# A change to a kernel

A Trainium2 kernel in Tile. Each change is traced through the code before it is run; then its result is given, and at the end why.

## The inputs

From the reference program:

~~~python
D_MODEL = 1024
BATCH = 1
SEQ = 1024
DEPTH = 1
CHUNK = 64
MIX_WIDTH = D_MODEL
ATT_WIDTH = MIX_WIDTH // 2
GMLP_WIDTH = MIX_WIDTH - ATT_WIDTH
ATT_HEAD_DIM = 64
ATT_VDIM = 2 * ATT_HEAD_DIM
ATT_HEADS = ATT_WIDTH // ATT_VDIM
Q_BLOCK = 128
GMLP_BLOCK = 128
GMLP_GROUPS = 4
GMLP_GROUP_DIM = GMLP_WIDTH // GMLP_GROUPS
IN_WIDTH = 3 * ATT_WIDTH + 2 * GMLP_WIDTH
PEER_HEADS = 8
PEER_KEYS = 128
PEER_EXPERTS = PEER_KEYS * PEER_KEYS
PEER_TOPK = 16
PEER_QDIM = 256
PEER_HALF = PEER_QDIM // 2
PEER_TOKEN_BLOCK = 128
EPS = 1e-6
kernel_name = 'hybrid_diffattn_gmlp_peer_block'
_drawn_inputs = setup_inputs
def setup_inputs(seed: int = 0) -> dict:
    key = jax.random.key(seed)
    ks = jax.random.split(key, 20)
    f32 = jnp.float32
    nrm = lambda k, shp, sc: jax.random.normal(k, shp, f32) * sc
    return {
        'x': nrm(ks[0], (BATCH, SEQ, D_MODEL), 1.0),
        'w_in': nrm(ks[1], (DEPTH, D_MODEL, IN_WIDTH), D_MODEL ** -0.5),
        'lam_q1': nrm(ks[2], (DEPTH, ATT_HEAD_DIM), 0.1),
        'lam_k1': nrm(ks[3], (DEPTH, ATT_HEAD_DIM), 0.1),
        'lam_q2': nrm(ks[4], (DEPTH, ATT_HEAD_DIM), 0.1),
        'lam_k2': nrm(ks[5], (DEPTH, ATT_HEAD_DIM), 0.1),
        'g_subln': 1.0 + nrm(ks[6], (DEPTH, ATT_VDIM), 0.02),
        'w_s': nrm(ks[7], (DEPTH, GMLP_GROUPS, GMLP_BLOCK, GMLP_BLOCK), GMLP_BLOCK ** -0.5),
        'b_s': 1.0 + nrm(ks[8], (DEPTH, GMLP_GROUPS, GMLP_BLOCK), 0.02),
        'g_gv': 1.0 + nrm(ks[9], (DEPTH, GMLP_WIDTH), 0.02),
        'g_gout': 1.0 + nrm(ks[10], (DEPTH, GMLP_WIDTH), 0.02),
        'w_out': nrm(ks[11], (DEPTH, MIX_WIDTH, D_MODEL), MIX_WIDTH ** -0.5),
        'g_mix': 1.0 + nrm(ks[12], (DEPTH, D_MODEL), 0.02),
        'g_ffn': 1.0 + nrm(ks[13], (DEPTH, D_MODEL), 0.02),
        'peer_wq': nrm(ks[14], (DEPTH, D_MODEL, PEER_HEADS * PEER_QDIM), D_MODEL ** -0.5),
        'peer_keys': nrm(ks[15], (DEPTH, PEER_HEADS, 2, PEER_KEYS, PEER_HALF), PEER_HALF ** -0.5),
        'peer_wu': nrm(ks[16], (DEPTH, PEER_EXPERTS, D_MODEL), D_MODEL ** -0.5),
        'peer_wv': nrm(ks[17], (DEPTH, PEER_EXPERTS, D_MODEL), PEER_HEADS ** -0.5),
        'g_final': 1.0 + nrm(ks[18], (D_MODEL,), 0.02),
    }
def setup_inputs(seed=0):
    import zlib
    import numpy as np
    out = dict(_drawn_inputs(seed))
    spreads = {}
    factors = {'g_subln': 10.582,
     'b_s': 26.703,
     'g_gv': 21.018,
     'g_gout': 8.636,
     'g_ffn': 8.732,
     'g_final': 8.42}
    for name, (base, spread) in spreads.items():
        noise = np.random.default_rng([zlib.crc32(name.encode()), seed]).standard_normal(out[name].shape)
        drawn = base * np.exp(spread * noise) if base else spread * noise
        out[name] = __import__('jax').numpy.asarray(drawn.astype(out[name].dtype))
    for name, factor in factors.items():
        out[name] = (out[name] * factor).astype(out[name].dtype)
    return out
~~~

## The kernel

This version passes the check below. Parts that the changes do not touch are left out, as marked.

~~~python
import concourse.bass as bass
import concourse.tile as tile
from concourse import mybir
from concourse.masks import make_identity
F32 = mybir.dt.float32
F32R = mybir.dt.float32r
BF16 = mybir.dt.bfloat16
I32 = mybir.dt.int32
U32 = mybir.dt.uint32
AF = mybir.ActivationFunctionType
ALU = mybir.AluOpType
AX = mybir.AxisListType
PSUM = bass.MemoryType.PSUM
DRAM = bass.MemoryType.DRAM
P = 128
D = 1024
NT = 1024
NB = NT // P
DC = D // P
HD = 64
NH = 4
PH = 8
K = 16
EPS = 1e-6
SLOPES = [2.0 ** (-8.0 * (h + 1) / NH) for h in range(NH)]
# ... lines 26 to 31 stand in the diff
    from contextlib import ExitStack
    with ExitStack() as ctx:
        E = ctx.enter_context
# ... lines 35 to 89 stand in the diff
            t = sm.tile([P, 8], F32, name=name + "_t", tag="rs_t")[:, :n]
            dve.tensor_scalar(v, ms, inv, EPS, ALU.mult, ALU.add)
            dve.tensor_scalar(t.bitcast(I32), v.bitcast(I32), 1, None, ALU.logical_shift_right)
            dve.tensor_scalar(y.bitcast(I32), t.bitcast(I32), -1, 0x5F3759DF, ALU.mult, ALU.add)
            for _ in range(3):
                dve.scalar_tensor_tensor(t, y, -0.5, y, op0=ALU.mult, op1=ALU.mult)
                dve.tensor_tensor(t, t, v, ALU.mult)
                dve.scalar_tensor_tensor(y, t, 1.5, y, op0=ALU.add, op1=ALU.mult)
# ... lines 98 to 152 stand in the diff
                    jk = f1.tile([P, D], BF16, name=f"jk_{b}", tag="oh")
# ... lines 154 to 160 stand in the diff
                    for dc in range(DC):
# ... lines 162 to 170 stand in the diff
                            if c == 0:
                                for h in range(NH):
                                    hs = slice(h * P, (h + 1) * P)
                                    dve.tensor_scalar(t[:, hs], ps[b][:, hs], rs[b], HD ** -0.5 / SLOPES[h], ALU.mult, ALU.mult)
                                qT[b] = f4.tile([P, NH, P], F32, name=f"qT{b}", tag="qT")
# ... lines 176 to 186 stand in the diff
                            u[b] = f4.tile([P, 512], F32, name=f"u{b}", tag="u")
                            act.activation(u[b], ps[b], AF.Gelu_apprx_tanh, scale=rs[b])
# ... lines 189 to 196 stand in the diff
                    sq = f1.tile([P, 512], F32, name=f"sq{b}", tag="sq")
                    sq3 = sq.rearrange("p (a b) -> p a b", a=4)
                    m4 = sm.tile([P, 4], F32, name=f"m4{b}", tag="m4")
                    dve.tensor_tensor(sq, gv, gv, ALU.mult)
                    dve.tensor_reduce(m4, sq3, axis=AX.X, op=ALU.add)
                    r4 = rsqrt(m4, 4, 1.0 / P, f"rg{b}")
                    dve.tensor_tensor(gv3, gv3, r4.unsqueeze(2).to_broadcast([P, 4, P]), ALU.mult)
                    dve.tensor_tensor(gv, gv, ggv_r, ALU.mult)
                    pg = smp.tile([P, 512], F32, name=f"pg{b}", tag="smp")
                    y = mix[:, 512:1024]
                    for g in range(4):
                        pe.matmul(pg[:, g * P:(g + 1) * P], wsT[:, g, :], gv[:, g * P:(g + 1) * P], start=True, stop=True)
                    for g in range(4):
                        gs = slice(g * P, (g + 1) * P)
                        dve.scalar_tensor_tensor(y[:, gs], pg[:, gs], bsT[:, g:g + 1], u[b][:, gs], op0=ALU.add, op1=ALU.mult)
                    y3 = y.rearrange("p (a b) -> p a b", a=4)
                    dve.tensor_tensor(sq, y, y, ALU.mult)
                    m4b = sm.tile([P, 4], F32, name=f"m4b{b}", tag="m4")
                    dve.tensor_reduce(m4b, sq3, axis=AX.X, op=ALU.add)
                    r4b = rsqrt(m4b, 4, 1.0 / P, f"ry{b}")
# ... lines 217 to 242 stand in the diff
                            for j in range(kn):
                                pe.transpose(pt[:, j * P:(j + 1) * P], pm[0][:, (k0 + j) * P:(k0 + j + 1) * P], ident)
                            aT = f2.tile([P, 512], F32, name=f"aT{b}_{h}_{k0}", tag="qk")
                            act.activation(aT[:, :kn * P], pt[:, :kn * P], AF.Copy)
                            for j in range(kn):
                                pe.matmul(o_ps[:, h * P:(h + 1) * P], aT[:, j * P:(j + 1) * P],
# ... lines 249 to 262 stand in the diff
                    for fc in range(DC):
# ... lines 264 to 272 stand in the diff
                        sp.dma_start(t, d["x"][b * P:(b + 1) * P, cs])
# ... lines 274 to 281 stand in the diff
                    for hf in range(2):
                        act.activation(xs[:, hf * 512:(hf + 1) * 512], x1[b, hf], AF.Square, accum_out=ms2[:, hf:hf + 1])
                    dve.tensor_tensor(ms, ms2[:, 0:1], ms2[:, 1:2], ALU.add)
                    rs2_t[b] = sel.tile([P, 1], F32, name=f"rs2_{b}", tag="rs2")
# ... lines 286 to 296 stand in the diff
                        kt = f2.tile([P, 4, P], F32, name=f"kt{c}", tag="qk")
                        sp.dma_start(kt, d["keys"][:, c * 4:(c + 1) * 4, :])
                        wk_r = {}
                        for dq in range(DC // 2):
                            wq = wp.tile([P, 4, 256], F32, name=f"wq{c}_{dq}", tag="wraw")
                            sp.dma_start(wq, d["w_q"][:, c * 4:(c + 1) * 4, dq * 256:(dq + 1) * 256])
                            wr = wp.tile([P, 2, 512], F32, name=f"wk{c}_{dq}", tag="wraw")
                            for j in range(2):
                                pk = smp.tile([P, 512], F32, name=f"pk{c}_{dq}_{j}", tag="smp")
                                for q in range(4):
                                    pe.matmul(pk[:, q * P:(q + 1) * P], wq[:, q, j * P:(j + 1) * P], kt[:, q, :],
                                              start=True, stop=True)
                                act.activation(wr[:, j, :], pk, AF.Copy)
                            sp.dma_start(wk_d[c][dq], wr)
# ... lines 311 to 327 stand in the diff
                            s_ = ps[b][:, q * P:(q + 1) * P]
                            v_, i_ = vals[b][:, h, hf, :], idxs[b][:, h, hf, :]
                            rep = sm.tile([P, P], F32, name=f"rep{b}_{c}_{q}", tag="rep")
                            dve.max(v_[:, 0:8], s_)
                            dve.max_index(i_[:, 0:8], v_[:, 0:8], s_)
                            dve.match_replace(rep, v_[:, 0:8], s_, -3e38)
                            dve.max(v_[:, 8:16], rep)
                            dve.max_index(i_[:, 8:16], v_[:, 8:16], rep)
# ... lines 336 to 342 stand in the diff
            cand = f1.tile([P, PH, 64], F32, name=f"cand{b}", tag="cand")
            dve.tensor_tensor(cand[:, :, 0:16], v1[:, :, 0:1].to_broadcast([P, PH, 16]), v2, ALU.add)
            for (i0, i1, j1, o) in ((1, 4, 8, 16), (4, 8, 4, 40)):
                ni = i1 - i0
                dve.tensor_tensor(cand[:, :, o:o + ni * j1].rearrange("p h (i j) -> p h i j", i=ni),
                                  v1[:, :, i0:i1].unsqueeze(3).to_broadcast([P, PH, ni, j1]),
                                  v2[:, :, 0:j1].unsqueeze(2).to_broadcast([P, PH, ni, j1]), ALU.add)
            dve.tensor_tensor(cand[:, :, 56:64], v1[:, :, 8:16], v2[:, :, 0:1].to_broadcast([P, PH, 8]), ALU.add)
            best = f1.tile([P, PH, K], F32, name=f"best{b}", tag="best")
            pos = f1.tile([P, PH, K], U32, name=f"pos{b}", tag="pos")
            for h in range(PH):
                c_ = cand[:, h, :]
                dve.max(best[:, h, 0:8], c_)
                dve.max_index(pos[:, h, 0:8], best[:, h, 0:8], c_)
                rep = sm.tile([P, P], F32, name=f"rc{b}_{h}", tag="rep")[:, :64]
                dve.match_replace(rep, best[:, h, 0:8], c_, -3e38)
# ... lines 359 to 371 stand in the diff
            for s_ in starts:
                dve.scalar_tensor_tensor(ii, pf, float(s_), ii, op0=ALU.is_ge, op1=ALU.add)
            dve.scalar_tensor_tensor(jj, m16, -8.0, pf, op0=ALU.mult, op1=ALU.add)
# ... lines 375 to 381 stand in the diff
            dve.tensor_scalar(t, ii, 3.0, -24.0, ALU.mult, ALU.add)
            dve.tensor_tensor(t, t, m56, ALU.mult)
            dve.tensor_tensor(jj, jj, t, ALU.add)
            idb = f1.tile([P, PH, 2, K], BF16, name=f"idb{b}", tag="idb")
            dve.tensor_copy(idb, idxs)
            got = []
            for w, (nm, src) in enumerate((("i", ii), ("j", jj))):
                oh = f1.tile([P, PH, K, K], BF16, name=f"oh{nm}{b}", tag="oh")
                s3 = src.rearrange("p (h k) -> p h k", h=PH)
# ... lines 391 to 401 stand in the diff
            act.activation(g, g, AF.Exp)
            zs = sm.tile([P, PH], F32, name=f"zs{b}", tag="zs")
# ... lines 404 to 441 stand in the diff
    def chunked(a):
        return c(a.reshape(-1, P, a.shape[-1]).transpose(1, 0, 2))
# ... lines 444 to 449 stand in the diff
    r["g_ffn"] = c(i["g_ffn"][0].reshape(DC, P).T)
    r["g_ffn_row"] = c(i["g_ffn"][0])
    r["g_final"] = c(i["g_final"])
    r["g_gv"] = c(i["g_gv"][0])
    r["g_subln"] = c(i["g_subln"][0].reshape(P, 1))
    r["g_gout"] = c(i["g_gout"][0].reshape(4, P).T)
    r["b_s"] = c(i["b_s"][0].T)
    r["lam"] = np.concatenate([i["lam_q1"][0], i["lam_k1"][0], i["lam_q2"][0], i["lam_k2"][0]])
    r["w_s"] = c(i["w_s"][0].transpose(2, 0, 1))
    r["w_q"] = c(i["peer_wq"][0].T.reshape(16, P, D).transpose(1, 0, 2))
# ... lines 460 to 465 stand in the diff
    import concourse.bacc as _bacc
    import concourse.tile as _tile
    from concourse import mybir as _mybir
    from concourse.bass_utils import run_bass_kernel_spmd as _run
    nc = _bacc.Bacc("TRN2", target_bir_lowering=False, num_devices=1)
    arrays, d = {}, {}
    for name, a in _layouts(inputs).items():
        arrays[f"in_{name}_dram"] = a
        d[name] = nc.dram_tensor(f"in_{name}_dram", a.shape, _mybir.dt.from_np(a.dtype), kind="ExternalInput").ap()
    d["out"] = nc.dram_tensor("out_0_dram", (NT, D), _mybir.dt.from_np(_np.dtype("float32")), kind="ExternalOutput").ap()
# ... lines 476 to 479 left out
~~~

## The check

Each version is built for the chip and then run in the instruction-level simulator with its race detector on. The run must end, and the outputs must be finite and agree with the reference within bounds. A version can fail by a data race, a semaphore race, a deadlock, NaN or inf, wrong values, a read of memory that it has not written, or a refusal by the build. The simulator fills memory that was never written with NaN and refuses most reads of bytes that still belong to an earlier tile. Tile gives a tile its slot at its first write; tiles of one tag take their slots in the order in which the code first writes them, while other ready work may be reordered; a deadlock over slots is found when the kernel is built. The race detector takes semaphore waits and drains, with what follows from them, as order. Queue order serves between TensorE's matmuls and transposes, except in the row-tile case below; on another engine it does not order a compute instruction's write after an earlier compute instruction's read, whatever the distance. It also counts as data races, when nothing orders them, two engines on one PSUM bank and 32-partition quadrant, reads included; two matmuls from different row tiles of one tiling mode into one bank and quadrant; and two Pool instructions in which different Q7 cores both read or both write the same 16 partitions, the cores being counted from each operand's start partition. A wait on an engine's compute instruction covers its earlier compute instructions. Most reads of SBUF or PSUM bytes last written under another tensor's name are refused, padding included.

## Change 1, to the kernel above

~~~diff
--- before.py
+++ after.py
@@ -26,6 +26,13 @@
 LAM_INIT = 0.2
 NEG = -1e30
 PASSES = [[0], [1, 2, 3], [4, 5, 6, 7]]
+GATHER = [0, 1, 2, 3]
+DENSE = [4, 5, 6, 7]
+ND = len(DENSE)
+TD = ND * P
+TB = 32
+GRP = 4
+POOL_LO = 0
 def peer_block(tc, d):
     nc = tc.nc
     dve, act, pe, pool, sp = nc.vector, nc.scalar, nc.tensor, nc.gpsimd, nc.sync
@@ -35,55 +42,36 @@
         cp = E(tc.tile_pool(name="consts", bufs=1))
         dram = E(tc.tile_pool(name="scratch", bufs=1, space=DRAM))
         sm = E(tc.tile_pool(name="small", bufs=4))
-        gat = E(tc.tile_pool(name="gather", bufs=4))
-        gacc = E(tc.tile_pool(name="gacc", bufs=2))
+        gat = E(tc.tile_pool(name="gather", bufs=5))
         gxn = E(tc.tile_pool(name="gxn", bufs=1))
-        sel = E(tc.tile_pool(name="sel", bufs=NB))
-        big = E(tc.tile_pool(name="big", bufs=3, space=PSUM))
+        sel = E(tc.tile_pool(name="sel", bufs=6))
+        tpool = E(tc.tile_pool(name="tp", bufs=1))
+        accp = E(tc.tile_pool(name="accp", bufs=4, space=PSUM))
         smp = E(tc.tile_pool(name="smp", bufs=2, space=PSUM))
+        vpsp = E(tc.tile_pool(name="vpsp", bufs=1, space=PSUM))
         ident = cp.tile([P, P], F32, name="ident")
         make_identity(nc, ident)
-        def col(name, n):
-            t = cp.tile([P, n], F32, name="c_" + name)
+        def col(pool_, name, n):
+            t = pool_.tile([P, n], F32, name="c_" + name)
             sp.dma_start(t, d[name])
             return t
-        gmix = col("g_mix", DC)
-        gffn = col("g_ffn", DC)
-        gsub = col("g_subln", 1)
-        ggout = col("g_gout", 4)
-        bsT = col("b_s", 4)
-        def row(name, n):
-            t = cp.tile([P, n], F32, name="r_" + name)
+        def row(pool_, name, n):
+            t = pool_.tile([P, n], F32, name="r_" + name)
             sp.dma_start(t, d[name].partition_broadcast(P))
             return t
-        ggv_r = row("g_gv", 512)
-        lamv = row("lam", 4 * HD)
-        wsT = cp.tile([P, 4, P], F32, name="wsT")
-        sp.dma_start(wsT, d["w_s"])
-        pool.affine_select(out=wsT, in_=wsT, compare_op=ALU.is_ge, fill=0.0, base=0,
-                           pattern=[[0, 4], [1, P]], channel_multiplier=-1)
-        wo_sc = cp.tile([P, DC], F32, name="wo_sc")
-        dve.tensor_scalar(wo_sc[:, 0:4], gsub[:, 0:1].to_broadcast([P, 4]), 1.0 - LAM_INIT, None, ALU.mult)
-        dve.tensor_copy(wo_sc[:, 4:8], ggout)
-        base_i = gat.tile([P, NT], I32, name="base_i", tag="gat")
-        base = cp.tile([P, NT], F32, name="base")
-        pool.iota(base_i, pattern=[[1, NT]], base=-(NT - P), channel_multiplier=-1)
-        dve.tensor_copy(base, base_i)
-        dve.scalar_tensor_tensor(base, base, -1.0, base, op0=ALU.mult, op1=ALU.min)
-        dve.memset(base[0:64, NT - 64:NT], NEG)
-        io_i = cp.tile([P, K], I32, name="io_i")
+        gffn = col(cp, "g_ffn", DC)
+        io_i = cp.tile([P, P], I32, name="io_i")
+        iota = cp.tile([P, P], F32, name="iota")
         iota16 = cp.tile([P, K], BF16, name="iota16")
-        pool.iota(io_i, pattern=[[1, K]], base=0, channel_multiplier=0)
-        dve.tensor_copy(iota16, io_i)
-        lj = cp.tile([P, HD], F32, name="lj")
-        ls = cp.tile([P, 2], F32, name="ls")
-        for i in range(2):
-            dve.tensor_tensor(lj, lamv[:, i * 128:i * 128 + 64], lamv[:, i * 128 + 64:i * 128 + 128], ALU.mult)
-            dve.tensor_reduce(ls[:, i:i + 1], lj, axis=AX.X, op=ALU.add)
-        le = cp.tile([P, 2], F32, name="le")
-        act.activation(le, ls, AF.Exp)
-        neglam = cp.tile([P, 1], F32, name="neglam")
-        dve.scalar_tensor_tensor(neglam, le[:, 1:2], -LAM_INIT, le[:, 0:1], op0=ALU.add, op1=ALU.subtract)
+        pool.iota(io_i, pattern=[[1, P]], base=0, channel_multiplier=0)
+        dve.tensor_copy(iota, io_i)
+        dve.tensor_copy(iota16, io_i[:, 0:K])
+        NZ = 3
+        zt = []
+        for i in range(NZ):
+            z = cp.tile([P, 4, 2, 63], F32, name=f"z{i}")
+            pool.memset(z, 0.0)
+            zt.append(z)
         def rsqrt(ms, n, inv, name):
             v = sm.tile([P, 8], F32, name=name + "_v", tag="rs_v")[:, :n]
             y = sm.tile([P, 8], F32, name=name + "_y", tag="rs_y")[:, :n]
@@ -98,55 +86,83 @@
             return y
         x1_d = [dram.tile([P, D], F32, name=f"x1_{b}") for b in range(NB)]
         wk_d = [[dram.tile([P, 2, 512], F32, name=f"wk_{c}_{q}") for q in range(DC // 2)] for c in range(4)]
-        idx_t = {}
-        g_t = {}
+        gd = [dram.tile([P, P, TB], F32, name=f"gd_{i}") for i in range(TD // TB)]
+        sel_t = {}
         rs2_t = {}
+        xd = {}
         def front():
             fs = ExitStack()
             E2 = fs.enter_context
             kv = E2(tc.tile_pool(name="kv", bufs=1))
-            tpool = E2(tc.tile_pool(name="tp", bufs=4))
             wp = E2(tc.tile_pool(name="wp", bufs=3))
             ws = E2(tc.tile_pool(name="ws", bufs=3))
             f1 = E2(tc.tile_pool(name="f1", bufs=1))
             f2 = E2(tc.tile_pool(name="f2", bufs=2))
             f3 = E2(tc.tile_pool(name="f3", bufs=3))
             f4 = E2(tc.tile_pool(name="f4", bufs=4))
-            kT = [kv.tile([P, NH, P], F32, name=f"kT{b}") for b in range(NB)]
+            gmix = col(kv, "g_mix", DC)
+            gsub = col(kv, "g_subln", 1)
+            ggout = col(kv, "g_gout", 4)
+            bsT = col(kv, "b_s", 4)
+            ggv_r = row(kv, "g_gv", 512)
+            lamv = gat.tile([P, 4 * HD], F32, name="lamv", tag="gat")
+            sp.dma_start(lamv, d["lam"].partition_broadcast(P))
+            wsT = kv.tile([P, 4, P], F32, name="wsT")
+            sp.dma_start(wsT, d["w_s"])
+            pool.affine_select(out=wsT, in_=wsT, compare_op=ALU.is_ge, fill=0.0, base=0,
+                               pattern=[[0, 4], [1, P]], channel_multiplier=-1)
+            wo_sc = kv.tile([P, DC], F32, name="wo_sc")
+            dve.tensor_scalar(wo_sc[:, 0:4], gsub[:, 0:1].to_broadcast([P, 4]), 1.0 - LAM_INIT, None, ALU.mult)
+            dve.tensor_copy(wo_sc[:, 4:8], ggout)
+            base_i = gat.tile([P, NT], I32, name="base_i", tag="gat")
+            base = kv.tile([P, NT], F32, name="base")
+            pool.iota(base_i, pattern=[[1, NT]], base=-(NT - P), channel_multiplier=-1)
+            dve.tensor_copy(base, base_i)
+            dve.scalar_tensor_tensor(base, base, -1.0, base, op0=ALU.mult, op1=ALU.min)
+            dve.memset(base[0:64, NT - 64:NT], NEG)
+            lj = kv.tile([P, HD], F32, name="lj")
+            ls = kv.tile([P, 2], F32, name="ls")
+            for i in range(2):
+                dve.tensor_tensor(lj, lamv[:, i * 128:i * 128 + 64], lamv[:, i * 128 + 64:i * 128 + 128], ALU.mult)
+                dve.tensor_reduce(ls[:, i:i + 1], lj, axis=AX.X, op=ALU.add)
+            le = kv.tile([P, 2], F32, name="le")
+            act.activation(le, ls, AF.Exp)
+            neglam = kv.tile([P, 1], F32, name="neglam")
+            dve.scalar_tensor_tensor(neglam, le[:, 1:2], -LAM_INIT, le[:, 0:1], op0=ALU.add, op1=ALU.subtract)
+            kT = kv.tile([P, NH, NT], F32, name="kT")
             vv = [kv.tile([P, 512], F32, name=f"v{b}") for b in range(NB)]
-            def split_w(src, sc, name):
+            def split_w(src, name):
                 hi = ws.tile([P, 512], F32R, name=name + "h", tag="wh")
                 lo = ws.tile([P, 512], F32R, name=name + "l", tag="wl")
-                act.activation(hi, src, AF.Copy, scale=sc)
-                dve.scalar_tensor_tensor(lo, src, sc, hi, op0=ALU.mult, op1=ALU.subtract)
+                act.activation(hi, src, AF.Copy)
+                dve.tensor_tensor(lo, src, hi, ALU.subtract)
                 return hi, lo
             def mm3(ps, sh, sl, wh, wl, first, last):
                 pe.matmul(ps, sh, wh, start=first, stop=False)
                 pe.matmul(ps, sh, wl, start=False, stop=False)
                 pe.matmul(ps, sl, wh, start=False, stop=last)
-            def transpose_split(src, scale, name):
-                hi = tpool.tile([P, DC, P], F32R, name=name + "h", tag="th")
-                lo = tpool.tile([P, DC, P], F32R, name=name + "l", tag="tl")
+            def transpose_split(src, sc, hi, lo, i, name):
+                ts_ = slice(i * P, (i + 1) * P)
                 for q in range(2):
                     pt = smp.tile([P, 512], F32, name=f"{name}p{q}", tag="smp")
                     for j in range(4):
                         pe.transpose(pt[:, j * P:(j + 1) * P], src[:, (q * 4 + j) * P:(q * 4 + j + 1) * P], ident)
-                    h_, l_ = hi[:, q * 4:q * 4 + 4, :], lo[:, q * 4:q * 4 + 4, :]
-                    pt3 = pt.rearrange("p (a b) -> p a b", a=4)
-                    act.activation(h_, pt3, AF.Copy)
-                    dve.tensor_tensor(l_, pt3, h_, ALU.subtract)
-                return hi, lo
+                    for j in range(4):
+                        c = q * 4 + j
+                        pj = pt[:, j * P:(j + 1) * P]
+                        act.activation(hi[:, c, ts_], pj, AF.Copy, scale=sc[:, c:c + 1])
+                        dve.scalar_tensor_tensor(lo[:, c, ts_], pj, sc[:, c:c + 1], hi[:, c, ts_],
+                                                 op0=ALU.mult, op1=ALU.subtract)
+            def pair(nb, name):
+                return [tpool.tile([P, DC, nb * P], F32R, name=name + x, tag="t" + x) for x in "hl"]
             def banks(blocks, name):
-                r = {}
-                for i, b in enumerate(blocks):
-                    if i % 2 == 0:
-                        t = big.tile([P, 2, 512], F32, name=f"{name}_{b}", tag="big")
-                    r[b] = t[:, i % 2, :]
-                return r
+                return {b: accp.tile([P, 512], F32, name=f"{name}_{b}", tag="acc") for b in blocks}
             for pi, blocks in enumerate(PASSES):
                 nbk = len(blocks)
-                xT, rs = {}, {}
-                for b in blocks:
+                rs = {}
+                at = {b: slice(i * P, (i + 1) * P) for i, b in enumerate(blocks)}
+                xT = pair(nbk, f"xT{pi}")
+                for i, b in enumerate(blocks):
                     xt = f2.tile([P, D], F32, name=f"x_{b}", tag="x4k")
                     sp.dma_start(xt, d["x"][b * P:(b + 1) * P, :])
                     ms = sm.tile([P, 1], F32, name=f"ms_{b}", tag="ms")
@@ -154,7 +170,13 @@
                     act.activation(jk, xt, AF.Square, accum_out=ms)
                     rs[b] = f4.tile([P, 1], F32, name=f"rs_{b}", tag="rs")
                     dve.tensor_copy(rs[b], rsqrt(ms, 1, 1.0 / D, f"rx{b}"))
-                    xT[b] = transpose_split(xt, None, f"xT{b}")
+                    xc = f2.tile([P, DC, P], F32, name=f"xc_{b}", tag="x4k")
+                    sp.dma_start(xc, d["xT"][:, :, b * P:(b + 1) * P])
+                    for c in range(DC):
+                        h_ = xT[0][:, c, at[b]]
+                        act.activation(h_, xc[:, c, :], AF.Copy, scale=gmix[:, c:c + 1])
+                        dve.scalar_tensor_tensor(xT[1][:, c, at[b]], xc[:, c, :], gmix[:, c:c + 1], h_,
+                                                 op0=ALU.mult, op1=ALU.subtract)
                 qT, gvn, u = {}, {}, {}
                 for c in range(5):
                     ps = banks(blocks, f"win{c}")
@@ -162,9 +184,9 @@
                         if dc % 2 == 0:
                             wr = wp.tile([P, 2, 512], F32, name=f"wi_{pi}_{c}_{dc}", tag="wraw")
                             sp.dma_start(wr, d["w_in"][:, dc:dc + 2, c * 512:(c + 1) * 512])
-                        wh, wl = split_w(wr[:, dc % 2, :], gmix[:, dc:dc + 1], f"wi{pi}_{c}_{dc}")
+                        wh, wl = split_w(wr[:, dc % 2, :], f"wi{pi}_{c}_{dc}")
                         for b in blocks:
-                            mm3(ps[b], xT[b][0][:, dc, :], xT[b][1][:, dc, :], wh, wl, dc == 0, dc == DC - 1)
+                            mm3(ps[b], xT[0][:, dc, at[b]], xT[1][:, dc, at[b]], wh, wl, dc == 0, dc == DC - 1)
                     for b in blocks:
                         if c < 2:
                             t = f2.tile([P, 512], F32, name=f"qk{c}_{b}", tag="qk")
@@ -176,11 +198,11 @@
                                 dst = qT[b]
                             else:
                                 act.activation(t, ps[b], AF.Copy, scale=rs[b])
-                                dst = kT[b]
+                                dst = kT[:, :, b * P:(b + 1) * P]
                             pt = smp.tile([P, 512], F32, name=f"qkp{c}_{b}", tag="smp")
                             for h in range(NH):
                                 pe.transpose(pt[:, h * P:(h + 1) * P], t[:, h * P:(h + 1) * P], ident)
-                            act.activation(dst.rearrange("p a b -> p (a b)"), pt, AF.Copy)
+                            act.activation(dst, pt.rearrange("p (a b) -> p a b", a=NH), AF.Copy)
                         elif c == 2:
                             act.activation(vv[b], ps[b], AF.Copy, scale=rs[b])
                         elif c == 3:
@@ -189,8 +211,8 @@
                         else:
                             gvn[b] = f2.tile([P, 512], F32, name=f"gv{b}", tag="gv")
                             act.activation(gvn[b], ps[b], AF.Gelu_apprx_tanh, scale=rs[b])
-                mixT = {}
-                for b in blocks:
+                mixT = pair(nbk, f"mT{pi}")
+                for bi, b in enumerate(blocks):
                     mix = f2.tile([P, D], F32, name=f"mix{b}", tag="x4k")
                     gv = gvn[b]
                     gv3 = gv.rearrange("p (a b) -> p a b", a=4)
@@ -217,26 +239,31 @@
                     dve.tensor_tensor(y3, y3, r4b.unsqueeze(2).to_broadcast([P, 4, P]), ALU.mult)
                     L = (b + 1) * P
                     boff = NT - L
-                    o_ps = smp.tile([P, 512], F32, name=f"ops{b}", tag="smp")
+                    o_ps = accp.tile([P, 512], F32, name=f"ops{b}", tag="acc")
+                    iz = sm.tile([P, NH], F32, name=f"iz{b}", tag="iz")
                     for h in range(NH):
                         pm = []
-                        rz = sm.tile([P, 2], F32, name=f"rz{b}_{h}", tag="rz")
                         z = sm.tile([P, 2], F32, name=f"z{b}_{h}", tag="z")
                         for m in range(2):
-                            s_ps = big.tile([P, NT], F32, name=f"s{b}_{h}_{m}", tag="big")
-                            for kb in range(b + 1):
-                                pe.matmul(s_ps[:, kb * P:(kb + 1) * P], qT[b][m * HD:(m + 1) * HD, h, :],
-                                          kT[kb][m * HD:(m + 1) * HD, h, :], start=True, stop=True)
                             t = f3.tile([P, NT], F32, name=f"t{b}_{h}_{m}", tag="t")
-                            nm = sm.tile([P, 1], F32, name=f"nm{b}_{h}_{m}", tag="nm")
-                            dve.tensor_tensor_reduce(t[:, :L], s_ps[:, :L], base[:, boff:], -SLOPES[h], 3e38,
-                                                     ALU.add, ALU.min, nm)
-                            act.activation(t[:, :L], t[:, :L], AF.Exp, scale=-1.0, bias=nm, accum_out=z[:, m:m + 1])
+                            nm = sm.tile([P, 2], F32, name=f"nm{b}_{h}_{m}", tag="nm")
+                            nq = (L + 511) // 512
+                            for q in range(nq):
+                                l0, l1 = q * 512, min(L, q * 512 + 512)
+                                s_ps = accp.tile([P, 512], F32, name=f"s{b}_{h}_{m}_{q}", tag="acc")
+                                pe.matmul(s_ps[:, :l1 - l0], qT[b][m * HD:(m + 1) * HD, h, :],
+                                          kT[m * HD:(m + 1) * HD, h, l0:l1], start=True, stop=True)
+                                dve.tensor_tensor_reduce(t[:, l0:l1], s_ps[:, :l1 - l0], base[:, boff + l0:boff + l1],
+                                                         -SLOPES[h], 3e38, ALU.add, ALU.min, nm[:, q:q + 1])
+                            if nq == 2:
+                                dve.tensor_tensor(nm[:, 0:1], nm[:, 0:1], nm[:, 1:2], ALU.min)
+                            act.activation(t[:, :L], t[:, :L], AF.Exp, scale=-1.0, bias=nm[:, 0:1], accum_out=z[:, m:m + 1])
                             pm.append(t)
-                        dve.reciprocal(rz, z)
-                        dve.tensor_tensor(rz[:, 1:2], rz[:, 1:2], neglam, ALU.mult)
-                        dve.tensor_scalar(pm[1][:, :L], pm[1][:, :L], rz[:, 1:2], None, ALU.mult)
-                        dve.scalar_tensor_tensor(pm[0][:, :L], pm[0][:, :L], rz[:, 0:1], pm[1][:, :L], op0=ALU.mult, op1=ALU.add)
+                        cz = sm.tile([P, 1], F32, name=f"cz{b}_{h}", tag="cz")
+                        dve.reciprocal(iz[:, h:h + 1], z[:, 0:1])
+                        dve.reciprocal(cz, z[:, 1:2])
+                        dve.scalar_tensor_tensor(cz, cz, z[:, 0:1], neglam, op0=ALU.mult, op1=ALU.mult)
+                        dve.scalar_tensor_tensor(pm[0][:, :L], pm[1][:, :L], cz, pm[0][:, :L], op0=ALU.mult, op1=ALU.add)
                         for k0 in range(0, b + 1, 4):
                             kn = min(4, b + 1 - k0)
                             pt = smp.tile([P, 512], F32, name=f"at{b}_{h}_{k0}", tag="smp")
@@ -249,14 +276,15 @@
                                           vv[k0 + j][:, h * P:(h + 1) * P], start=(k0 + j == 0), stop=(k0 + j == b))
                     o = mix[:, 0:512]
                     o3 = o.rearrange("p (a b) -> p a b", a=4)
-                    act.activation(o, o_ps, AF.Copy)
+                    for h in range(NH):
+                        act.activation(o3[:, h, :], o_ps[:, h * P:(h + 1) * P], AF.Copy, scale=iz[:, h:h + 1])
                     sq2 = f1.tile([P, 512], F32, name=f"sq2{b}", tag="sq")
                     dve.tensor_tensor(sq2, o, o, ALU.mult)
                     m4c = sm.tile([P, 4], F32, name=f"m4c{b}", tag="m4")
                     dve.tensor_reduce(m4c, sq2.rearrange("p (a b) -> p a b", a=4), axis=AX.X, op=ALU.add)
                     r4c = rsqrt(m4c, 4, 1.0 / P, f"ro{b}")
                     dve.tensor_tensor(o3, o3, r4c.unsqueeze(2).to_broadcast([P, 4, P]), ALU.mult)
-                    mixT[b] = transpose_split(mix, None, f"mT{b}")
+                    transpose_split(mix, wo_sc, mixT[0], mixT[1], bi, f"mT{b}")
                 x1, msq = {}, {}
                 for hf in range(2):
                     ps = banks(blocks, f"wo{hf}")
@@ -264,9 +292,9 @@
                         if fc % 2 == 0:
                             wr = wp.tile([P, 2, 512], F32, name=f"wo_{pi}_{hf}_{fc}", tag="wraw")
                             sp.dma_start(wr, d["w_out"][:, fc:fc + 2, hf * 512:(hf + 1) * 512])
-                        wh, wl = split_w(wr[:, fc % 2, :], wo_sc[:, fc:fc + 1], f"wo{pi}_{hf}_{fc}")
+                        wh, wl = split_w(wr[:, fc % 2, :], f"wo{pi}_{hf}_{fc}")
                         for b in blocks:
-                            mm3(ps[b], mixT[b][0][:, fc, :], mixT[b][1][:, fc, :], wh, wl, fc == 0, fc == DC - 1)
+                            mm3(ps[b], mixT[0][:, fc, at[b]], mixT[1][:, fc, at[b]], wh, wl, fc == 0, fc == DC - 1)
                     for b in blocks:
                         t = f4.tile([P, 512], F32, name=f"x1_{b}_{hf}", tag=("qT", "u")[hf])
                         cs = slice(hf * 512, (hf + 1) * 512)
@@ -274,8 +302,10 @@
                         dve.tensor_tensor(t, t, ps[b], ALU.add)
                         sp.dma_start(x1_d[b][:, cs], t)
                         x1[b, hf] = t
-                xsT = {}
-                for b in blocks:
+                xsT = pair(nbk, f"sT{pi}")
+                if blocks == DENSE:
+                    xd["T"] = xsT
+                for bi, b in enumerate(blocks):
                     ms2 = sm.tile([P, 2], F32, name=f"ms2_{b}", tag="ms2")
                     ms = sm.tile([P, 1], F32, name=f"ms2s_{b}", tag="ms")
                     xs = f2.tile([P, D], F32, name=f"xs_{b}", tag="x4k")
@@ -286,11 +316,11 @@
                     dve.tensor_copy(rs2_t[b], rsqrt(ms, 1, 1.0 / D, f"rf{b}"))
                     for hf in range(2):
                         act.activation(xs[:, hf * 512:(hf + 1) * 512], x1[b, hf], AF.Copy, scale=rs2_t[b])
-                    xsT[b] = transpose_split(xs, None, f"sT{b}")
+                    transpose_split(xs, gffn, xsT[0], xsT[1], bi, f"sT{b}")
                 vals, idxs = {}, {}
                 for b in blocks:
-                    vals[b] = f4.tile([P, PH, 2, K], F32, name=f"vals{b}", tag="vals")
-                    idxs[b] = f4.tile([P, PH, 2, K], U32, name=f"idxs{b}", tag="idxs")
+                    vi = f4.tile([P, 2, PH, 2, K], F32, name=f"vi{b}", tag="qT")
+                    vals[b], idxs[b] = vi[:, 0], vi[:, 1].bitcast(U32)
                 for c in range(4):
                     ps = banks(blocks, f"sc{c}")
                     if pi == 0:
@@ -311,17 +341,17 @@
                             wk_r[dq] = wr
                             for j in range(2):
                                 dc = dq * 2 + j
-                                wh, wl = split_w(wr[:, j, :], gffn[:, dc:dc + 1], f"wk{pi}_{c}_{dc}")
+                                wh, wl = split_w(wr[:, j, :], f"wk{pi}_{c}_{dc}")
                                 for b in blocks:
-                                    mm3(ps[b], xsT[b][0][:, dc, :], xsT[b][1][:, dc, :], wh, wl, dc == 0, dc == DC - 1)
+                                    mm3(ps[b], xsT[0][:, dc, at[b]], xsT[1][:, dc, at[b]], wh, wl, dc == 0, dc == DC - 1)
                     else:
                         for dc in range(DC):
                             if dc % 2 == 0:
                                 wr = wp.tile([P, 2, 512], F32, name=f"wk_{pi}_{c}_{dc}", tag="wraw")
                                 sp.dma_start(wr, wk_d[c][dc // 2])
-                            wh, wl = split_w(wr[:, dc % 2, :], gffn[:, dc:dc + 1], f"wk{pi}_{c}_{dc}")
+                            wh, wl = split_w(wr[:, dc % 2, :], f"wk{pi}_{c}_{dc}")
                             for b in blocks:
-                                mm3(ps[b], xsT[b][0][:, dc, :], xsT[b][1][:, dc, :], wh, wl, dc == 0, dc == DC - 1)
+                                mm3(ps[b], xsT[0][:, dc, at[b]], xsT[1][:, dc, at[b]], wh, wl, dc == 0, dc == DC - 1)
                     for b in blocks:
                         for q in range(4):
                             h, hf = (c * 4 + q) // 2, q % 2
@@ -336,7 +366,8 @@
                 for b in blocks:
                     select(b, vals[b], idxs[b], f1, f2)
                 for b in blocks:
-                    gather(b)
+                    if b in GATHER:
+                        gather(b)
             fs.close()
         def select(b, vals, idxs, f1, f2):
             v1, v2 = vals[:, :, 0, :], vals[:, :, 1, :]
@@ -359,13 +390,13 @@
                 dve.max(best[:, h, 8:16], rep)
                 dve.max_index(pos[:, h, 8:16], best[:, h, 8:16], rep)
             n = PH * K
-            pf = f1.tile([P, n], F32, name=f"pf{b}", tag="pf")
+            pf = f1.tile([P, n], BF16, name=f"pf{b}", tag="pf")
             dve.tensor_copy(pf, pos.rearrange("p h k -> p (h k)"))
-            m16 = f1.tile([P, n], F32, name=f"m16{b}", tag="m16")
-            m40 = f1.tile([P, n], F32, name=f"m40{b}", tag="m40")
-            m56 = f1.tile([P, n], F32, name=f"m56{b}", tag="m56")
-            ii = f1.tile([P, n], F32, name=f"ii{b}", tag="ii")
-            jj = f1.tile([P, n], F32, name=f"jj{b}", tag="jj")
+            m16 = f1.tile([P, n], BF16, name=f"m16{b}", tag="m16")
+            m40 = f1.tile([P, n], BF16, name=f"m40{b}", tag="m40")
+            m56 = f1.tile([P, n], BF16, name=f"m56{b}", tag="m56")
+            ii = f1.tile([P, n], BF16, name=f"ii{b}", tag="ii")
+            jj = f1.tile([P, n], BF16, name=f"jj{b}", tag="jj")
             dve.tensor_scalar(ii, pf, 16.0, None, ALU.is_ge)
             dve.tensor_copy(m16, ii)
             starts = [24, 32, 40, 44, 48, 52] + list(range(56, 64))
@@ -375,7 +406,7 @@
             dve.scalar_tensor_tensor(jj, ii, -8.0, jj, op0=ALU.mult, op1=ALU.add)
             dve.tensor_scalar(m40, pf, 40.0, None, ALU.is_ge)
             dve.tensor_scalar(m56, pf, 56.0, None, ALU.is_ge)
-            t = f1.tile([P, n], F32, name=f"tt{b}", tag="tt")
+            t = f1.tile([P, n], BF16, name=f"tt{b}", tag="tt")
             dve.tensor_scalar(t, ii, 4.0, -16.0, ALU.mult, ALU.add)
             dve.tensor_tensor(t, t, m40, ALU.mult)
             dve.tensor_tensor(jj, jj, t, ALU.add)
@@ -391,11 +422,9 @@
                 io4 = iota16.unsqueeze(1).unsqueeze(1).to_broadcast([P, PH, K, K])
                 dve.tensor_tensor(oh, s3.unsqueeze(3).to_broadcast([P, PH, K, K]), io4, ALU.is_equal)
                 dve.tensor_tensor(oh, oh, idb[:, :, w, :].unsqueeze(2).to_broadcast([P, PH, K, K]), ALU.mult)
-                r = f1.tile([P, n], F32, name=f"r{nm}{b}", tag="r" + nm)
+                r = sel.tile([P, n], F32, name=f"r{nm}{b}", tag="r" + nm)
                 dve.tensor_reduce(r.rearrange("p (h k) -> p h k", h=PH), oh, axis=AX.X, op=ALU.add)
                 got.append(r)
-            idx_t[b] = sel.tile([P, n], I32, name=f"idx{b}", tag="idx")
-            dve.scalar_tensor_tensor(idx_t[b], got[0], 128.0, got[1], op0=ALU.mult, op1=ALU.add)
             g = sel.tile([P, n], F32, name=f"g{b}", tag="g")
             g3 = g.rearrange("p (h k) -> p h k", h=PH)
             dve.tensor_tensor(g3, best, best[:, :, 0:1].to_broadcast([P, PH, K]), ALU.subtract)
@@ -404,38 +433,150 @@
             dve.tensor_reduce(zs, g3, axis=AX.X, op=ALU.add)
             dve.reciprocal(zs, zs)
             dve.tensor_tensor(g3, g3, zs.unsqueeze(2).to_broadcast([P, PH, K]), ALU.mult)
-            g_t[b] = g
+            sel_t[b] = (got[0], got[1], g)
+        def transposed(src, name, dt, dst):
+            pt = smp.tile([P, 512], F32, name=name + "p", tag="smp")
+            pe.transpose(pt[:, 0:P], src, ident)
+            dve.tensor_copy(dst, pt[:, 0:P])
+            return dst
+        def finish(b, y, g_row):
+            ms = sm.tile([P, 1], F32, name=f"ms3_{b}", tag="ms")
+            jk = gat.tile([P, D], BF16, name=f"jk3_{b}", tag="gat")
+            act.activation(jk, y, AF.Square, accum_out=ms)
+            r = rsqrt(ms, 1, 1.0 / D, f"rl{b}")
+            dve.scalar_tensor_tensor(y, y, r, g_row, op0=ALU.mult, op1=ALU.mult)
+            sp.dma_start(d["out"][b * P:(b + 1) * P, :], y)
+        def grow(name, b):
+            t = gat.tile([P, D], F32, name=f"{name}_{b}", tag="gat")
+            sp.dma_start(t, d[name].partition_broadcast(P))
+            return t
         def gather(b):
             n = PH * K
-            acc = gacc.tile([P, D], F32, name=f"acc{b}", tag="acc")
-            sp.dma_start(acc, x1_d[b])
+            i1, i2, g = sel_t[b]
+            ef = sel.tile([P, n], F32, name=f"ef{b}", tag="ef")
+            dve.scalar_tensor_tensor(ef, i1, 128.0, i2, op0=ALU.mult, op1=ALU.add)
+            idx = sel.tile([P, n], I32, name=f"idx{b}", tag="idx")
+            dve.tensor_copy(idx, ef)
+            idxT = transposed(ef, f"et{b}", I32, sel.tile([P, P], I32, name=f"idxT{b}", tag="idxT"))
             xn = gxn.tile([P, D], F32, name=f"xn{b}", tag="xn")
-            gffn_r = gat.tile([P, D], F32, name=f"gffn_r{b}", tag="gat")
-            sp.dma_start(gffn_r, d["g_ffn_row"].partition_broadcast(P))
-            dve.scalar_tensor_tensor(xn, acc, rs2_t[b], gffn_r, op0=ALU.mult, op1=ALU.mult)
-            h = gacc.tile([P, n], F32, name=f"h{b}", tag="h")
-            def fetch(j, src, nm):
-                t = gat.tile([P, D], F32, name=f"{nm}{b}_{j}", tag="gat")
+            x1 = gat.tile([P, D], F32, name=f"gx1{b}", tag="gat")
+            sp.dma_start(x1, x1_d[b])
+            gr = grow("g_ffn_row", b)
+            dve.scalar_tensor_tensor(xn, x1, rs2_t[b], gr, op0=ALU.mult, op1=ALU.mult)
+            h = gxn.tile([P, n], F32, name=f"h{b}", tag="h")
+            def fetch(src, ix, nm):
+                t = gat.tile([P, D], F32, name=f"{nm}", tag="gat")
                 pool.indirect_dma_start(out=t, out_offset=None, in_=d[src],
-                                        in_offset=bass.IndirectOffsetOnAxis(ap=idx_t[b][:, j:j + 1], axis=0))
+                                        in_offset=bass.IndirectOffsetOnAxis(ap=ix, axis=0))
                 return t
             for j in range(n):
-                t = fetch(j, "w_u", "u")
+                t = fetch("w_u", idx[:, j:j + 1], f"u{b}_{j}")
                 dve.tensor_tensor_reduce(t, t, xn, 1.0, 0.0, ALU.mult, ALU.add, h[:, j:j + 1])
-            a = gacc.tile([P, n], F32, name=f"a{b}", tag="a")
+            a = gxn.tile([P, n], F32, name=f"a{b}", tag="a")
             act.activation(a, h, AF.Gelu_apprx_tanh)
-            dve.tensor_tensor(a, a, g_t[b], ALU.mult)
-            for j in range(n):
-                t = fetch(j, "w_v", "v")
-                dve.scalar_tensor_tensor(acc, t, a[:, j:j + 1], acc, op0=ALU.mult, op1=ALU.add)
-            ms = sm.tile([P, 1], F32, name=f"ms3_{b}", tag="ms")
-            gfin_r = gat.tile([P, D], F32, name=f"gfin_r{b}", tag="gat")
-            sp.dma_start(gfin_r, d["g_final"].partition_broadcast(P))
-            act.activation(xn, acc, AF.Square, accum_out=ms)
-            r = rsqrt(ms, 1, 1.0 / D, f"rl{b}")
-            dve.scalar_tensor_tensor(acc, acc, r, gfin_r, op0=ALU.mult, op1=ALU.mult)
-            sp.dma_start(d["out"][b * P:(b + 1) * P, :], acc)
+            dve.tensor_tensor(a, a, g, ALU.mult)
+            aT = transposed(a, f"at{b}", F32, gxn.tile([P, P], F32, name=f"aT{b}", tag="aT"))
+            aT4 = aT.rearrange("p (g t) -> p g t", g=4)
+            vps = vpsp.tile([P, 2, 512], F32, name=f"vps{b}", tag="vps")
+            for tt in range(32):
+                z = zt[(tt // 2) % NZ]
+                if tt % 2 == 0:
+                    dve.tensor_copy(z[:, :, :, 31], aT4[:, :, tt:tt + 2])
+                for q in range(4):
+                    t_ = 32 * q + tt
+                    v = fetch("w_v", idxT[:, t_:t_ + 1], f"v{b}_{t_}")
+                    for hf in range(2):
+                        pe.matmul(vps[32 * q:32 * q + 32, hf, :], z[:, q, tt % 2, 31 - tt:63 - tt],
+                                  v[:, hf * 512:(hf + 1) * 512], start=(tt == 0), stop=(tt == 31),
+                                  skip_group_check=True)
+            y = gxn.tile([P, D], F32, name=f"y{b}", tag="xn")
+            sp.dma_start(y, x1_d[b])
+            dve.tensor_tensor(y, y, vps.rearrange("p a b -> p (a b)"), ALU.add)
+            finish(b, y, grow("g_final", b))
+        def dense():
+            fs = ExitStack()
+            E2 = fs.enter_context
+            d1 = E2(tc.tile_pool(name="d1", bufs=1))
+            d2 = E2(tc.tile_pool(name="d2", bufs=2))
+            dA = E2(tc.tile_pool(name="dA", bufs=GRP))
+            xh, xl = xd["T"]
+            acc = {}
+            for b in DENSE:
+                acc[b] = d1.tile([P, D], F32, name=f"dacc{b}")
+                sp.dma_start(acc[b], x1_d[b])
+            def vbuf(x, dt, name):
+                return d1.tile([P, GRP, D], dt, name=name, tag="v" + x)
+            for bi, b in enumerate(DENSE):
+                i1, i2, g = sel_t[b]
+                gT = d2.tile([P, 3, P], F32, name=f"gT{b}", tag="gT")
+                for k_, s_ in enumerate((i1, i2, g)):
+                    transposed(s_, f"gt{b}_{k_}", F32, gT[:, k_, :])
+                for c in range(P // TB):
+                    ci = bi * (P // TB) + c
+                    st = vbuf("hl"[ci % 2], F32, f"st{ci}").rearrange("p a (b t) -> p (a b) t", t=TB)
+                    for t0 in range(0, TB, 4):
+                        t_ = c * TB + t0
+                        oh2 = d2.tile([P, 4, P], F32, name=f"oh2_{ci}_{t0}", tag="ga")
+                        oh1 = dA.tile([P, 4, P], F32, name=f"oh1_{ci}_{t0}", tag="ah")
+                        dve.tensor_tensor(oh2, gT[:, 1, t_:t_ + 4].unsqueeze(2).to_broadcast([P, 4, P]),
+                                          iota.unsqueeze(1).to_broadcast([P, 4, P]), ALU.is_equal)
+                        for j in range(4):
+                            dve.tensor_scalar(oh1[:, j, :], iota, gT[:, 0, t_ + j:t_ + j + 1],
+                                              gT[:, 2, t_ + j:t_ + j + 1], ALU.is_equal, ALU.mult)
+                        pg = smp.tile([P, 512], F32, name=f"pgg{ci}_{t0}", tag="smp")
+                        for j in range(4):
+                            pe.matmul(pg[:, j * P:(j + 1) * P], oh2[:, j, :], oh1[:, j, :], start=True, stop=True)
+                        act.activation(st[:, :, t0:t0 + 4], pg.rearrange("p (t i) -> p i t", t=4), AF.Copy)
+                    sp.dma_start(gd[ci], st)
+            for gi in range(P // GRP):
+                gg = d2.tile([P, TD // TB, GRP, TB], F32, name=f"gg{gi}", tag="gg")
+                for ci in range(TD // TB):
+                    sp.dma_start(gg[:, ci], gd[ci][:, gi * GRP:(gi + 1) * GRP, :])
+                vh, vl = vbuf("h", F32R, f"vh{gi}"), vbuf("l", F32R, f"vl{gi}")
+                ah, al = [], []
+                for k_ in range(GRP):
+                    e = gi * GRP + k_
+                    ur = d2.tile([P, D], F32, name=f"ur{e}", tag="ur")
+                    sp.dma_start(ur, d["w_uT"][e])
+                    uh = d2.tile([P, D], F32R, name=f"uh{e}", tag="uh")
+                    ul = d2.tile([P, D], F32R, name=f"ul{e}", tag="ul")
+                    act.activation(uh, ur, AF.Copy)
+                    dve.tensor_tensor(ul, ur, uh, ALU.subtract)
+                    hp = accp.tile([P, 512], F32, name=f"hp{e}", tag="acc")
+                    for dc in range(DC):
+                        ds_ = slice(dc * P, (dc + 1) * P)
+                        pe.matmul(hp[:, :TD], uh[:, ds_], xh[:, dc, :], start=(dc == 0), stop=False)
+                        pe.matmul(hp[:, :TD], uh[:, ds_], xl[:, dc, :], start=False, stop=False)
+                        pe.matmul(hp[:, :TD], ul[:, ds_], xh[:, dc, :], start=False, stop=(dc == DC - 1))
+                    ga = d2.tile([P, TD // TB, TB], F32, name=f"ga{e}", tag="ga")
+                    act.activation(ga.rearrange("p a b -> p (a b)"), hp[:, :TD], AF.Gelu_apprx_tanh)
+                    dve.tensor_tensor(ga, ga, gg[:, :, k_, :], ALU.mult)
+                    gf = ga.rearrange("p a b -> p (a b)")
+                    a_h = dA.tile([P, TD], F32R, name=f"ah{e}", tag="ah")
+                    a_l = dA.tile([P, TD], F32R, name=f"al{e}", tag="al")
+                    act.activation(a_h, gf, AF.Copy)
+                    dve.tensor_tensor(a_l, gf, a_h, ALU.subtract)
+                    ah.append(a_h)
+                    al.append(a_l)
+                    vr = d2.tile([P, D], F32, name=f"vr{e}", tag="vr")
+                    sp.dma_start(vr, d["w_v"][e * P:(e + 1) * P, :])
+                    act.activation(vh[:, k_, :], vr, AF.Copy)
+                    dve.tensor_tensor(vl[:, k_, :], vr, vh[:, k_, :], ALU.subtract)
+                for bi, b in enumerate(DENSE):
+                    bs = slice(bi * P, (bi + 1) * P)
+                    for hf in range(2):
+                        hs = slice(hf * 512, (hf + 1) * 512)
+                        op = accp.tile([P, 512], F32, name=f"op{gi}_{b}_{hf}", tag="acc")
+                        for k_ in range(GRP):
+                            pe.matmul(op, ah[k_][:, bs], vh[:, k_, hs], start=(k_ == 0), stop=False)
+                            pe.matmul(op, ah[k_][:, bs], vl[:, k_, hs], start=False, stop=False)
+                            pe.matmul(op, al[k_][:, bs], vh[:, k_, hs], start=False, stop=(k_ == GRP - 1))
+                        dve.tensor_tensor(acc[b][:, hs], acc[b][:, hs], op, ALU.add)
+            for b in DENSE:
+                finish(b, acc[b], grow("g_final", b))
+            fs.close()
         front()
+        dense()
 def _layouts(inputs):
     import numpy as np
     c = np.ascontiguousarray
@@ -444,6 +585,7 @@
     i = {k: np.asarray(v) for k, v in inputs.items()}
     r = {}
     r["x"] = c(i["x"].reshape(NT, D))
+    r["xT"] = chunked(r["x"].T)
     r["w_in"] = chunked(i["w_in"][0])
     r["w_out"] = chunked(i["w_out"][0])
     r["g_mix"] = c(i["g_mix"][0].reshape(DC, P).T)
@@ -460,6 +602,7 @@
     r["keys"] = c(i["peer_keys"][0].reshape(16, P, P).transpose(2, 0, 1))
     r["w_u"] = c(i["peer_wu"][0])
     r["w_v"] = c(i["peer_wv"][0])
+    r["w_uT"] = c(i["peer_wu"][0].reshape(P, P, DC, P).transpose(0, 3, 2, 1).reshape(P, P, D))
     return r
 def kernel(**inputs):
     import numpy as _np
~~~

### Trace

1. Hunks in order.
- Constants `GATHER`, `DENSE`, `TD=512`, `TB=32`, `GRP=4`.
- Pools: `gat` 5, `sel` 6, `tp` 1; PSUM `accp` 4, `smp` 2, `vpsp` 1; zeroed `z0..z2`.
- `gd` scratch (16 tiles of [128,128,32]). Constants move into `kv`; `kT` becomes one [P,NH,NT] tile.
- Scales move from the weights to the transposed activations; `d["xT"]` is loaded.
- Scores come in 512-column pieces; softmax normalisation moves after the PV product.
- `vals`/`idxs` share a `vi` tile in tag `qT`.
- `select` scratch becomes BF16; ids stay F32.
- `gather` does its V sum on the PE; blocks 4 to 7 use `dense()`. `w_uT` and `xT` layouts are added.

2. PSUM space. `accp` holds 4 x [P,512] F32, 4 banks. `smp` holds 2. `vps` [P,2,512] is 2 banks, bufs 1. That is exactly 8 banks.

3. SBUF during `front`, bytes per partition.
- `consts`: 512+32+512+512+32+3*2016 = 7648.
- `small`: (11*32+512)*4 = 3456.
- `gat` 20480; `gxn` 4096+3*512 = 5632; `sel` 6*(6*512+32) = 18624; `tp` 2*16384 = 32768. Outer sum 88608.
- `kv`: 16384+16384+4096+2048+2048+256+8*32 = 41472.
- `wp` 12288, `ws` 12288, `f3` 12288.
- `f1`: 4096+2048+2048+512+512+7*256+512 = 11520.
- `f2`: 8192*2 = 16384. `f4`: 4128*4 = 16512.

The inner sum is 122752 and the total 211360. The Trainium skill's SBUF page leaves about 208 KiB, 212992 bytes, so 1632 remain.

4. SBUF during `dense`. `d1`: 4*4096 + 2*16384 = 49152. `d2`: 2*(1536+2048+8192+4*4096) = 56320. `dA`: 4*4096 = 16384. Sum 121856; with 88608 it is 210464. It fits, provided front's pools are closed, and `fs.close()` stands at the end of `front`.

5. Does `tp` with one slot block itself? In each pass `xT` is last read by the c=4 matmuls, `mixT` is first written afterwards, and `xsT` after the `wo` matmuls. The last pass has `blocks == DENSE`, so `xd["T"] = xsT` and nothing later writes tags `th`/`tl`. The pool lies outside `front`, so the bytes survive until `dense`.

6. Can `sel` with 6 slots deadlock? `ri6` reuses the slot of `ri0`, whose last reader is `ef` in `gather(0)`, issued in pass 0. `g0` ends at `dve.tensor_tensor(a, a, g, ALU.mult)`, and `rs2_0` ends at `xn`. Blocks 4 to 7 stay live to `dense`, four of six slots. Every release precedes its demand.

7. Tag `qT`, 4 slots of 2048 bytes: `vi` is 2*8*2*16*4 = 2048. In the pass of four, `qT4..7` end with attention, the `x1_b_0` tiles end with the `xs` activations, and `vi` is first written at c=0 of the score loop. The U32 view is of the same tile, so no foreign name is read. All 16 values of each (h, hf) are written before `select`.

8. Attention. For b=0, L=128, nq=1; `nm[:, 1:2]` is unwritten and also unread, because the min runs only `if nq == 2`. For b=7, L=1024: pieces 0:512 and 512:1024, with `base[:, boff + l0:boff + l1]`, boff=0. For b=4, L=640: the second piece has 128 columns, boff=384, so `base` 896:1024, which includes the masked corner. Correct.

Algebra: `cz = neglam*z0/z1`, `pm0 += cz*pm1`, and the output is scaled by `iz = 1/z0`. This equals e0/z0 - lam*e1/z1.

9. The two `m` values use row tiles 0 and 64. Could they share a bank unordered? Each piece has its own `s_ps`. A slot is reused only after the DVE reduction that read it, and that reduction waited on the matmul. Ordered through the semaphore. `o_ps` is first written after head 0's pieces, leaving three slots to cycle.

10. `transpose_split`: ACT reads `pj` for j=1 while DVE may read `pj` for j=0 of the same `pt` bank. The skill's PSUM page counts even two reads in one bank and quadrant as a collision. Tile tracks banks and serialises any same-bank pair of engines within a tensor; `pt` is one tensor, so the pair gets an order at some cost in time.

11. Scales: `wo_sc[:, c]` is per input feature, and mixT has feature on partition and chunk c; `gffn` and `gmix` match likewise. `xT` is `chunked(x.T)`, [P, DC, NT], agreeing with `xc`.

12. `select` in BF16: positions 0 to 63, `ii` 0 to 15, and products such as 3*15-24 stay well under 256, exact in BF16. Reductions write F32 `r`.

13. Gather V. `aT` has partition = (h,k), column = token. At tt=0, `z0[:,:,:,31]` takes tokens 32q+0 and 32q+1; the slice 31:63 puts the value in output column 0. At tt=17, `zt[8%3]`, variant 1, slice 14:46: index 31 is column 17. At tt=31, slice 0:32, column 31. All other columns are zeros from `pool.memset`.

Each quadrant and `hf` bank begins with `start=(tt == 0)`. `first_mm` clears only that bank and quadrant, so the four quadrants interleave safely; they are column tiles of one row tile. The output starts 0/32/64/96 are legal. Rewriting `z0` at tt=6 waits on the matmuls of tt=0,1 as a tracked WAR.

14. Indices: `ef` is at most 16383, exact in F32; the transpose against `ident` preserves it, and the copy to I32 is exact. `idxT[:, t_]` gives row n the expert of token t_, matching z's contraction. `xn` frees its slot before `y` is written.

15. Dense gate. `oh2` marks i2 and `oh1` carries g at i1, contracted over the 128 choices: `pg[i2, (t,i1)]`, permuted to `st[:, i1, t]`. `st` rearranges [4,1024] to [128,32]. Eight trips of t0 fill all 32 tokens before `sp.dma_start(gd[ci], st)`. `gg[:, ci]` takes [P,4,32] from it through a tracked DRAM tile.

16. Dense products. `w_uT[i1][p, dc*128+i2]` comes from transpose (0,3,2,1), so `uh[:, ds_]` is [feature, i2]; `xh[:, dc, :]` is [feature, 512 tokens]. Token order bi*128+c*32+t equals ci*32+t. `w_v[e*P:(e+1)*P]` has i2 on partitions, matching `ah`.

17. Dense slots: `ah`/`al` have 4 and a group holds 4, released by its `op` matmuls before the next group asks. `oh1` released earlier. `vh`, one slot, passes from `st14` after its DMA, then group to group. `hp` and `op` cycle four banks with readers in order. No cycle.

18. Weighing: no fault was followed to an end. The riskiest accesses are the quadrant-interleaved accumulation into `vps`, closed by `start=(tt == 0)` per quadrant, and the 1632 bytes of SBUF spare. A pass is the forecast; a refusal over space or operand rules is the main remaining risk.

Verdict before the run: it passes the check (chance of passing: 82 in 100).

### Result

The version passed the check.

## Why change 1 passed

A near version was refused by the build:

~~~text
ValueError: Not enough space for pool "f4" with 16.125 kb per partition, max_allocated=0 in MemoryType.SB. There was 14.5625 kb per partition left
  Pool allocated at kernel.py:102
  line 619, in kernel: peer_block(tc, d)
  line 40, in peer_block: with ExitStack() as ctx:
~~~

From that version to this one:

~~~diff
--- before.py
+++ after.py
@@ -106,5 +106,6 @@
             bsT = col(kv, "b_s", 4)
             ggv_r = row(kv, "g_gv", 512)
-            lamv = row(f1, "lam", 4 * HD)
+            lamv = gat.tile([P, 4 * HD], F32, name="lamv", tag="gat")
+            sp.dma_start(lamv, d["lam"].partition_broadcast(P))
             wsT = kv.tile([P, 4, P], F32, name="wsT")
             sp.dma_start(wsT, d["w_s"])
@@ -441,5 +442,5 @@
         def finish(b, y, g_row):
             ms = sm.tile([P, 1], F32, name=f"ms3_{b}", tag="ms")
-            jk = gxn.tile([P, D], BF16, name=f"jk3_{b}", tag="jk")
+            jk = gat.tile([P, D], BF16, name=f"jk3_{b}", tag="gat")
             act.activation(jk, y, AF.Square, accum_out=ms)
             r = rsqrt(ms, 1, 1.0 / D, f"rl{b}")
@@ -516,6 +517,6 @@
                     for t0 in range(0, TB, 4):
                         t_ = c * TB + t0
-                        oh2 = d2.tile([P, 4, P], F32, name=f"oh2_{ci}_{t0}", tag="oh2")
-                        oh1 = d2.tile([P, 4, P], F32, name=f"oh1_{ci}_{t0}", tag="oh1")
+                        oh2 = d2.tile([P, 4, P], F32, name=f"oh2_{ci}_{t0}", tag="ga")
+                        oh1 = dA.tile([P, 4, P], F32, name=f"oh1_{ci}_{t0}", tag="ah")
                         dve.tensor_tensor(oh2, gT[:, 1, t_:t_ + 4].unsqueeze(2).to_broadcast([P, 4, P]),
                                           iota.unsqueeze(1).to_broadcast([P, 4, P]), ALU.is_equal)
~~~

It could most easily have broken on SBUF space in `front`. The Tile pools open together there sum to 211360 bytes per partition. Pool `f4` needs 4*(2048+2048+32) = 16512 bytes, exactly the 16.125 kb of the message.

In the near version `lamv` cost 1024 bytes in `f1`, and tag `jk` cost 2048 in `gxn`, which is open throughout. The message left 14.5625 kb, 14912 bytes, so `f4` was short by 1600. Both tiles now borrow slots of tag `gat`, whose five 4096-byte slots exist anyway. That frees 3072 bytes, and 1472 remain. The `jk` move alone would have sufficed for `f4` (448 spare); the `lamv` move alone would not (576 short). Neither was run alone.

The refusal named `f4`, a pool of `front`, not one of `dense`. There `oh2` and `oh1` in `d2` would have added 2*2*2048 = 8192 bytes to 210464, past the limit of about 212832 that the message implies. Tags `ga` and `ah` take them at no cost. That second refusal is likely, not run.

The deciding rule, that open pools must fit together in a partition, comes from the message; the SBUF page's roughly 208 KiB agrees. Sharing is safe because each borrowed slot is at least as large as its tile (`lamv` takes 1024 and `jk` 2048 bytes of a 4096-byte `gat` slot; `oh2` and `oh1` match theirs) and the earlier tiles are released first.

On a chip. No chip run of this version is shown, and a pass in the simulator leaves that open.

The trace in hindsight. The forecast was right. Steps 3 and 4 decided it; their pool sums, 211360 and 210464, recount correctly, and `f4` matches the message.

Step 3 is false in "so 1632 remain": 14912 bytes left with 3072 more in use gives 212832 in all and 1472 spare. Step 18 repeats it in "the 1632 bytes of SBUF spare". The message does not show where the other 160 bytes go.

No other false step was found. No line of `peer_block` is left out, since the marked lines stand in the diff, so step 3 counts every tag that the printed code opens; the body of `make_identity` is not printed. The pass settles the space and slot doubts for the build, where a deadlock over slots is found, and the `vps` doubt for the simulator only.

To carry over. When a change adds pools or moves tiles between them, add up every pool open at once, in bytes, for each phase, and count a scratch tile in a long-lived pool against phases that never use it.
